# A change to a kernel

A Trainium2 kernel in raw Bass. Each change is traced through the code before it is run; then its result is given, and at the end why.

## The inputs

From the reference program:

~~~python
D_MODEL = 1024
BATCH = 1
SEQ = 1024
DEPTH = 1
DEC_BATCH = 8
DEC_SEQ = 1
PAST_LEN = 8192
PAGE_SIZE = 128
D_MIX = D_MODEL
D_CONV = D_MIX // 2
D_RET = D_MIX - D_CONV
RET_HEADS = 4
RET_HD = D_RET // RET_HEADS
CONV_WIDTH = 31
CONV_BUF = CONV_WIDTH - 1
RET_CHUNK = 128
ROPE_BASE = 10000.0
N_EXPERTS = 64
TOP_K = 6
N_GROUPS = 8
TOPK_GROUPS = 4
D_EXPERT = D_MODEL // 4
D_SHARED = D_EXPERT
ROUTED_SCALE = 2.5
MOE_BLOCK = 128
EPS = 1e-6
D_IN = 2 * D_CONV + 4 * D_RET
kernel_name = 'hybrid_conv_retention_moe_step'
F32 = jnp.float32
_drawn_inputs = setup_inputs
def setup_inputs(seed: int = 0) -> dict:
    key = jax.random.key(seed)
    ks = jax.random.split(key, 32)
    nrm = jax.random.normal
    D = D_MODEL
    return {
        'x_prompt': nrm(ks[0], (BATCH, SEQ, D), F32),
        'x_sample': nrm(ks[1], (DEC_BATCH, DEC_SEQ, D), F32),
        'c_prompt': nrm(ks[2], (BATCH, D), F32),
        'c_sample': nrm(ks[3], (DEC_BATCH, D), F32),
        'state_conv': 0.5 * nrm(ks[4], (DEPTH, DEC_BATCH, CONV_BUF, D_CONV), F32),
        'state_ret': 4.0 * nrm(ks[5], (DEPTH, DEC_BATCH, RET_HEADS, RET_HD, RET_HD), F32),
        'w_ada': 0.5 * D ** -0.5 * nrm(ks[6], (DEPTH, D, 6 * D), F32),
        'b_ada': 0.02 * nrm(ks[7], (DEPTH, 6 * D), F32),
        'g_mix': 1.0 + 0.02 * nrm(ks[8], (DEPTH, D), F32),
        'g_ffn': 1.0 + 0.02 * nrm(ks[9], (DEPTH, D), F32),
        'w_in': D ** -0.5 * nrm(ks[10], (DEPTH, D, D_IN), F32),
        'conv_w': CONV_WIDTH ** -0.5 * nrm(ks[11], (DEPTH, CONV_WIDTH, D_CONV), F32),
        'conv_b': 0.02 * nrm(ks[12], (DEPTH, D_CONV), F32),
        'conv_norm_g': 1.0 + 0.02 * nrm(ks[13], (DEPTH, D_CONV), F32),
        'conv_norm_b': 0.02 * nrm(ks[14], (DEPTH, D_CONV), F32),
        'ret_norm_g': 1.0 + 0.02 * nrm(ks[15], (DEPTH, D_RET), F32),
        'ret_norm_b': 0.02 * nrm(ks[16], (DEPTH, D_RET), F32),
        'w_out': D_MIX ** -0.5 * nrm(ks[17], (DEPTH, D_MIX, D), F32),
        'w_router': D ** -0.5 * nrm(ks[18], (DEPTH, D, N_EXPERTS), F32),
        'router_bias': 0.01 * nrm(ks[19], (DEPTH, N_EXPERTS), F32),
        'w1': D ** -0.5 * nrm(ks[20], (DEPTH, N_EXPERTS, D, D_EXPERT), F32),
        'w3': D ** -0.5 * nrm(ks[21], (DEPTH, N_EXPERTS, D, D_EXPERT), F32),
        'w2': D_EXPERT ** -0.5 * nrm(ks[22], (DEPTH, N_EXPERTS, D_EXPERT, D), F32),
        'ws1': D ** -0.5 * nrm(ks[23], (DEPTH, D, D_SHARED), F32),
        'ws3': D ** -0.5 * nrm(ks[24], (DEPTH, D, D_SHARED), F32),
        'ws2': D_SHARED ** -0.5 * nrm(ks[25], (DEPTH, D_SHARED, D), F32),
        'g_final': 1.0 + 0.02 * nrm(ks[26], (D,), F32),
    }
def setup_inputs(seed=0):
    import zlib
    import numpy as np
    out = dict(_drawn_inputs(seed))
    spreads = {}
    factors = {'g_mix': 2.864,
     'conv_norm_g': 4.073,
     'conv_norm_b': 6.124,
     'ret_norm_b': 5.031,
     'g_final': 7.669,
     'conv_b': 3.279,
     'ret_norm_g': 2.783}
    for name, (base, spread) in spreads.items():
        noise = np.random.default_rng([zlib.crc32(name.encode()), seed]).standard_normal(out[name].shape)
        drawn = base * np.exp(spread * noise) if base else spread * noise
        out[name] = __import__('jax').numpy.asarray(drawn.astype(out[name].dtype))
    for name, factor in factors.items():
        out[name] = (out[name] * factor).astype(out[name].dtype)
    return out
~~~

## The kernel

This version passes the check below. Parts that the changes do not touch are left out, as marked.

~~~python
import numpy as np
import concourse.bass as bass
import concourse.mybir as mybir
from concourse.alu_op_type import AluOpType as ALU
from contextlib import ExitStack
P = 128
D = 1024
KT = D // P
SEQ, NS = 1024, 8
TP = SEQ // P
NT = TP + 1
ROWS = NT * P
DC, DR, H, HD = 512, 512, 4, 128
CT = DC // P
CW = 31
PAST = 8192
NE, NG, PER, TOPG, TOPK = 64, 8, 8, 4, 6
DE = 256
FT = DE // P
# ... lines 20 to 22 left out
MAXBLK = -(-(TOKENS * TOPK + NE * (P - 1)) // P)
# ... lines 24 to 27 left out
RING = 4
WE = KT * 2 * DE + FT * D
# ... lines 30 to 42 left out
    def at(self, base):
        self.base, self.k = base, 0
def build(nc, t, out):
    with ExitStack() as ctx:
        def sb(name, shape, dt=F32):
            return ctx.enter_context(nc.sbuf_tensor(name, shape, dt))
        def sem(name):
            return ctx.enter_context(nc.semaphore(name))
# ... lines 51 to 54 left out
        h_scaled, h_ready, x_posed, hT_ready, ub_done, ua_done, uq_done, uk_done, uv_done, ug_done, sig_ready = (
            sem(n) for n in "h_scaled h_ready x_posed hT_ready ub_done ua_done uq_done uk_done uv_done ug_done sig_ready".split())
        glu_ready, q_rot, k_rot, v_ready, sg_ready, glu_posed, win_ready, q_posed, qT_ready, k_posed, kT_ready = (
            sem(n) for n in "glu_ready q_rot k_rot v_ready sg_ready glu_posed win_ready q_posed qT_ready k_posed kT_ready".split())
        scores_done, sm_ready, kd_ready, ret_done, S_ready, conv_ready, win_shifted, sum1_done, cen_ready = (
            sem(n) for n in "scores_done sm_ready kd_ready ret_done S_ready conv_ready win_shifted sum1_done cen_ready".split())
        sq_ready, sum2_done, std_c, cnorm_ready, catA_part, gn_var, gn_std, gn_ready, ret_ready, ret_posed = (
            sem(n) for n in "sq_ready sum2_done std_c cnorm_ready catA_part gn_var gn_std gn_ready ret_ready ret_posed".split())
        catB_ready, wout_done, y_gated, x2_ready, norm2_ssq, norm2_std, x2_stored, h2_ready, h2_stored, h2_posed = (
            sem(n) for n in "catB_ready wout_done y_gated x2_ready norm2_ssq norm2_std x2_stored h2_ready h2_stored h2_posed".split())
        h2T_ready, router_done, score_ready, topk_done, cvec_in, cvec_posed, cvec_ready, glu_last_out = (
            sem(n) for n in "h2T_ready router_done score_ready topk_done cvec_in cvec_posed cvec_ready glu_last_out".split())
        newconv_out, newret_out, s0_in, sconv_in, cs_posed, cs_half, s_cross_done, crossT_ready, cross_posed = (
            sem(n) for n in "newconv_out newret_out s0_in sconv_in cs_posed cs_half s_cross_done crossT_ready cross_posed".split())
        sret_ready, vmask_ready, state_mm, state_upd, tri_in, pairs_ready, pos_done, pad_ready, table_filled = (
            sem(n) for n in "sret_ready vmask_ready state_mm state_upd tri_in pairs_ready pos_done pad_ready table_filled".split())
        dest_ready, slots_out, slot_in, slot_posed, slot_ready, blk_ready, blkrow_posed, blkrow_ready, shw_in = (
            sem(n) for n in "dest_ready slots_out slot_in slot_posed slot_ready blk_ready blkrow_posed blkrow_ready shw_in".split())
        xg_in, xg_posed, xgT_ready, h_done, silu_ready, hid_ready, hid_posed, hidT_ready, y_done, y_evac = (
            sem(n) for n in "xg_in xg_posed xgT_ready h_done silu_ready hid_ready hid_posed hidT_ready y_done y_evac".split())
        ysh_stored, w_ready, finv_in, x3_ready, fin_ssq, fin_std, dve_step, conv3_ready, pool_step = (
# ... lines 76 to 85 left out
        h2_rows = scratch("h2_rows", (ROWS, D))
        y_rows = scratch("y_rows", (ROWS * 8, D))
        slot_tab = scratch("slot_tab", (NSLOT, 1))
        W = sb("W", [P, KT * 3072 + KT * D])
        ada_w = [W[:, 12288 + 4096 * r:16384 + 4096 * r].rearrange("p (k n) -> p k n", k=KT) for r in range(3)]
        mod_sb = W[0:9, 24576:24576 + 6 * D]
# ... lines 92 to 107 stand in the diff
        fin = [W[:, 16384 + D * r:17408 + D * r] for r in range(2)]
        ident = sb("ident", [P, P])
# ... lines 110 to 116 left out
        w_rt = sb("w_rt", [P, KT, NE])
# ... lines 118 to 127 left out
        sig = sb("sig", [P, DC])
        junk = sig[:, :].bitcast(BF16)
# ... lines 130 to 132 left out
        k_r = sb("k_r", [P, DR])
        k_d = sb("k_d", [P, DR])
        v_t = sb("v_t", [P, DR])
        sg = sb("sg", [P, DR])
        win = sb("win", [P, CT, CW - 1 + P])
        qT = sb("qT", [P, H, P])
        kT = sb("kT", [P, H, P])
        sm = sb("sm", [P, H, P])
        S = sb("S", [P, H, HD])
# ... lines 142 to 144 left out
        h2T = cat
        xr = sb("xr", [P, D])
# ... lines 147 to 151 left out
        eps_c = sb("eps_c", [P, 1])
# ... lines 153 to 156 left out
        ssq1, std1, rstd1, ssq2, std2, rstd2 = (st[:, i:i + 1] for i in range(6))
# ... lines 158 to 160 left out
        sc_t, sel, top8s = tk[:, 0:64], tk[:, 64:128], tk[:, 128:192]
# ... lines 162 to 166 left out
        U = [ctx.enter_context(nc.psum_tensor(f"U{i}", [P, 512], F32)) for i in range(2)]
        X = ctx.enter_context(nc.psum_tensor("X", [P, D], F32))
        T0 = ctx.enter_context(nc.psum_tensor("T0", [P, 512], F32))
        R = ctx.enter_context(nc.psum_tensor("R", [P, D], F32))
        R2 = ctx.enter_context(nc.psum_tensor("R2", [P, 512], F32))
        Xk = X[:, :].rearrange("p (k n) -> p k n", k=KT)
        T4 = T0[:, :].rearrange("p (h n) -> p h n", h=4)
        inner, cross = (R[:, 512 * i:512 * i + 512].rearrange("p (h n) -> p h n", h=H) for i in range(2))
# ... lines 175 to 181 stand in the diff
        cnt_i = k_r[:, 256:320].bitcast(I32)
        dest = k_d[:, 0:NE]
        dst_f = v_t[:, 0:8]
        dst_i = qT[:, 0, 0:NT * 8].bitcast(I32).rearrange("p (t k) -> p t k", t=NT)
        slot_val = qT[:, 3, 0:NT * 8].rearrange("p (t k) -> p t k", t=NT)
        slot_row, pad_row, tri_f = cv[:, 0, :], cv[:, 1, :], cv[:, 2, :]
        tri_bf, ones_bf = (cv[:, 3, 64 * i:64 * i + 64].bitcast(BF16) for i in range(2))
# ... lines 189 to 195 left out
        pos_last = R2[:, 0:NE]
        count = R2[:, NE:2 * NE]
        gt_f, g_fin = mods[:, 0, :], mods[:, 1, :]
        y_of = y_rows.rearrange("(t p k) d -> t p k d", p=P, k=8)
# ... lines 200 to 208 left out
        def _(sp):
# ... lines 210 to 254 left out
            def store_route(m):
                sp.wait_ge(x2_ready, m + 1)
                sp.dma_start(x2_rows[bass.ds(m * P, P), :], xr[:, :]).then_inc(x2_stored, 16)
                sp.wait_ge(h2_ready, m + 1)
                sp.dma_start(h2_rows[bass.ds(m * P, P), :], xr[:, :]).then_inc(h2_stored, 16)
# ... lines 260 to 280 left out
            sp.dma_start(mods[0:NS, 0, :], mod_rows[1:9, D:2 * D]).then_inc(smod1_in, 16)
            sp.dma_start(mods[0:NS, 1, :], mod_rows[1:9, 0:D]).then_inc(smod1_in, 16)
            load_next(TP - 1)
            store_route(TP - 3)
            load_residual(TP - 2)
# ... lines 286 to 301 stand in the diff
                sp.dma_start(o[:, :, 0, :],
                             t["w1"][0][one].rearrange("a (k p) n -> p (a k) n", p=P)).then_inc(ring_in[r], 16)
                sp.dma_start(o[:, :, 1, :],
# ... lines 305 to 312 stand in the diff
            sp.dma_start(out["new_ret_prompt"][0, 0].rearrange("h d e -> d h e"), S[:, :, :]).then_inc(newret_out, 16)
            sp.wait_ge(y_gated, TP)
            sp.dma_start(mods[0:NS, 2, :], mod_rows[1:9, 2 * D:3 * D]).then_inc(smod2_in, 16)
            store_route(TP - 1)
            sp.dma_start(mods[0:NS, 3, :],
                         mod_rows[1:9, 4 * D:5 * D]).then_inc(smod3_in, 16)
            sp.dma_start(mods[0:NS, 4, :], mod_rows[1:9, 3 * D:4 * D]).then_inc(smod3_in, 16)
            load_residual(TP)
# ... lines 321 to 350 stand in the diff
            store_shared(NT - 2)
            store_shared(NT - 1)
# ... lines 353 to 358 left out
            with sp.Fori(1, NE // RING) as g:
                for r in range(RING):
                    before = sp.value_load(pend_i[0:1, bass.ds((g - 1) * RING + r, 1)], min_val=0, max_val=MAXBLK)
                    sp.wait_ge(y_done, before + NT)
# ... lines 363 to 401 left out
        def _(pe):
# ... lines 403 to 425 left out
            def project(i, g, done, free, n):
                pe.wait_ge(free, n)
# ... lines 428 to 430 left out
            def four(src, done, free, n, ready, m, bank=T4):
                pe.wait_ge(ready, m)
                pe.wait_ge(free, n)
# ... lines 434 to 436 left out
            def norm_sum(src, done, ready, n):
                pe.wait_ge(ready, n)
# ... lines 439 to 444 stand in the diff
                if tail:
                    four(q_r, q_posed, win_ready, j + 1, q_rot, j + 1)
                if front:
                    pe.wait_ge(hT_ready, i + 1)
# ... lines 449 to 460 left out
                if tail and prompt:
# ... lines 462 to 466 left out
                    pe.wait_ge(h2_ready, j)
# ... lines 468 to 475 left out
                if tail and not prompt:
                    pe.wait_ge(kT_ready, j + 1)
                    pe.wait_ge(s0_in, 16 * NS)
# ... lines 479 to 485 stand in the diff
                        last = tr(cross[0:NS, h, :], crossT[:, h, :], ident[:, :])
                    last.then_inc(cross_posed, 1)
                    pe.wait_ge(vmask_ready, 1)
                    for n in range(2 * H):
                        h, half = n // 2, n % 2
                        pe.wait_ge(state_upd, floor(n - 1))
# ... lines 492 to 498 stand in the diff
                    for c in range(CT):
                        pe.wait_ge(cs_half, 2 * (c))
                        for r in range(2):
                            last = tr(T0[:, 128 * r:128 * r + 120], sconv[0:120, r, P * c:P * c + P], ident[0:120, 0:120])
                        last.then_inc(cs_posed, 1)
                    pe.wait_ge(cs_half, 2 * (CT))
# ... lines 505 to 515 stand in the diff
                    norm_sum(cv, sum1_done, conv_ready, j + 1)
# ... lines 517 to 527 stand in the diff
                if front:
                    project(i, GK, uk_done, q_rot, i + 1)
                if nxt:
# ... lines 531 to 543 left out
            pe.wait_ge(win_in, 16 * KT)
# ... lines 545 to 549 left out
            body(1, route=False)
            with pe.Fori(2, TP) as i:
# ... lines 552 to 568 stand in the diff
                for c in range(KT):
                    last = tr(Xk[:, c, :], xgs[r][:, P * c:P * c + P], ident[:, :])
                last.then_inc(xg_posed, 1)
            def up(n, weights):
                pe.wait_ge(xgT_ready, n + 1)
# ... lines 574 to 576 left out
            def hidden_trans(n):
                pe.wait_ge(hid_ready, n + 1)
                for f in range(FT):
                    last = tr(T0[:, P * f:P * f + P], hid[:, P * f:P * f + P], ident[:, :])
                last.then_inc(hid_posed, 1)
            def down(n, weights):
                pe.wait_ge(hidT_ready, n + 1)
                pe.wait_ge(y_evac, n)
                for half in range(2):
                    for f in range(FT):
                        at = KT * 2 * DE + D * f + 512 * half
# ... lines 588 to 604 stand in the diff
            down(NT - 2, shw)
            hidden_trans(NT - 1)
            down(NT - 1, shw)
            pe.wait_ge(dest_ready, NT)
            pe.wait_ge(slot_in, 16)
            tr(U[0][:, 0:P], slot_row, ident[:, :]).then_inc(slot_posed, 1)
            pe.wait_ge(blk_ready, 1)
            mm(U[0][0:1, P:2 * P], blk_f, ident[:, :], start=True, stop=True).then_inc(blkrow_posed, 1)
# ... lines 613 to 638 left out
        def _(act):
# ... lines 640 to 643 left out
            nc.scalar.activation(hT[:, :, 0:9], X[:, 0:16 * KT].rearrange("p (k n) -> p k n", k=KT)[:, :, 0:9],
                                 ACT.Copy).then_inc(cT_ready, 1)
            act.wait_ge(cT_ready, 1)
            def norm1(i):
                act.wait_ge(x_in, 16 * (i + 1))
                act.wait_ge(glu_ready, i)
                nc.scalar.activation(junk, x_t[:, :], ACT.Square, accum_out=ssq1).then_inc(norm1_ssq, 1)
# ... lines 651 to 653 left out
                nc.scalar.activation(std1, ssq1, ACT.Sqrt, scale=1.0 / D, bias=eps_c[:, 0:1]).then_inc(norm1_std, 1)
                act.wait_ge(norm1_std, i + 1)
            def hT_copy(i):
# ... lines 657 to 662 stand in the diff
                    act.wait_ge(q_posed, j + 1)
# ... lines 664 to 676 stand in the diff
                    act.wait_ge(sig_ready, i + 1)
                if tail:
                    act.wait_ge(k_posed, j + 1)
                    nc.scalar.activation(kT[:, :, :], T4, ACT.Copy).then_inc(kT_ready, 1)
                    act.wait_ge(kT_ready, j + 1)
                if front:
                    act.wait_ge(uv_done, i + 1)
                    act.wait_ge(ret_done, i)
                    nc.scalar.activation(v_t[:, :], U[0][:, :], ACT.Copy).then_inc(v_ready, 1)
# ... lines 686 to 689 left out
                if tail and not prompt:
                    act.wait_ge(s_cross_done, 1)
                    nc.scalar.activation(crossT, R[:, 0:H * NS].rearrange("p (h b) -> p h b", h=H),
                                         ACT.Copy).then_inc(crossT_ready, 1)
                    act.wait_ge(crossT_ready, 1)
                    for c in range(CT):
                        act.wait_ge(cs_posed, c + 1)
                        for r in range(2):
                            nc.scalar.activation(cbuf[:, c, 4 * r:4 * r + 4, 0:CW - 1],
                              T0[:, 128 * r:128 * r + 120].rearrange("p (b w) -> p b w", b=4), ACT.Copy).then_inc(
                                  cs_half, 1)
                            act.wait_ge(cs_half, 2 * c + r + 1)
                if tail:
                    act.wait_ge(gn_var, j + 1)
# ... lines 704 to 720 stand in the diff
                    act.wait_ge(std_c, j + 1)
                if front:
                    act.wait_ge(ug_done, i + 1)
                    act.wait_ge(ret_ready, i)
                    nc.scalar.activation(sg[:, :], U[0][:, :], ACT.Silu).then_inc(sg_ready, 1)
                    act.wait_ge(sg_ready, i + 1)
                if tail:
                    act.wait_ge(cnorm_ready, j + 1)
                    act.wait_ge(router_done, m + 1)
                    for c in range(CT):
                        nc.scalar.activation(cat[:, c, :], cv[:, c, :], ACT.Silu, scale=cvec[:, CT + c:CT + c + 1],
                                             bias=cvec[:, 2 * CT + c:2 * CT + c + 1]).then_inc(catA_part, 1)
# ... lines 733 to 740 left out
                if tail:
                    act.wait_ge(ret_posed, j + 1)
                    nc.scalar.activation(cat[:, CT:, :], R24, ACT.Copy).then_inc(catB_ready, 1)
# ... lines 744 to 747 left out
            body(0, tail=False, route=False)
            body(1, route=False)
            with act.Fori(2, TP) as i:
# ... lines 751 to 757 stand in the diff
            def blk_silu(n):
# ... lines 759 to 767 stand in the diff
                blk_T(n + 1)
# ... lines 769 to 790 left out
        def _(dve):
            v = nc.vector
            own = Steps(dve, dve_step)
# ... lines 794 to 850 left out
            def residual(m):
                dve.wait_ge(wout_done, m + 1)
                if isinstance(m, int) and m == TP:
                    dve.wait_ge(smod2_in, 16)
                v.tensor_tensor(R[:, :], R[:, :], gt_m, ALU.mult).then_inc(y_gated, 1)
                dve.wait_ge(y_gated, m + 1)
                dve.wait_ge(xr_in, 16 * (m + 1))
                v.tensor_tensor(xr[:, :], R[:, :], xr[:, :], ALU.add).then_inc(x2_ready, 1)
                dve.wait_ge(x2_ready, m + 1)
            def norm2(m):
                dve.wait_ge(norm2_std, m + 1)
                link(v.reciprocal(rstd2, std2))
                if isinstance(m, int) and m == TP:
                    dve.wait_ge(smod3_in, 32)
                link(v.scalar_tensor_tensor(R[:, :], xr[:, :], rstd2, A_f, ALU.mult, ALU.mult))
                dve.wait_ge(x2_stored, 16 * (m + 1))
                v.tensor_tensor(xr[:, :], R[:, :], B_f, ALU.add).then_inc(h2_ready, 1)
                dve.wait_ge(h2_ready, m + 1)
            def top_k(m):
                dve.wait_ge(score_ready, m + 1)
                g3 = [P, NG, PER]
                link(v.tensor_tensor(sel, sc_t, bias_r[:, :], ALU.add))
                v.memset(scrap[:, :], 0.0)
                for g in range(NG):
                    ins = v.max(top8s[:, PER * g:PER * g + PER], sel[:, PER * g:PER * g + PER])
                link(ins)
                tops = top8s.rearrange("p (g e) -> p g e", g=NG)
                link(v.tensor_tensor(gsum, tops[:, :, 0], tops[:, :, 1], ALU.add))
                this, other = bc(gsum, g3), gsum.unsqueeze(1).to_broadcast(g3)
                pa, pb = (x.rearrange("p (g e) -> p g e", g=NG) for x in (pair_a, pair_b))
                v.tensor_tensor(pa, other, this, ALU.is_gt)
                link(v.tensor_tensor(pb, other, this, ALU.is_equal))
                link(v.tensor_tensor(pb, pb, lt[:, :, :], ALU.mult))
                link(v.tensor_tensor(pa, pa, pb, ALU.add))
                link(v.tensor_reduce(rank, pa, AX.X, ALU.add))
                link(v.tensor_scalar(keep, rank, float(TOPG), None, ALU.is_lt))
                link(v.tensor_scalar(pen, keep, BIG, -BIG, ALU.mult, ALU.add))
                s3 = sel.rearrange("p (g e) -> p g e", g=NG)
                link(v.tensor_tensor(s3, s3, bc(keep, g3), ALU.mult))
                link(v.tensor_tensor(s3, s3, bc(pen, g3), ALU.add))
                v.memset(scrap[:, :], 0.0)
                link(v.max(t8, sel))
                th = t8[:, TOPK - 1:TOPK]
                link(v.tensor_scalar(pair_a, sel, th, None, ALU.is_gt))
                link(v.tensor_reduce(ngt, pair_a, AX.X, ALU.add))
                v.tensor_scalar(need, ngt, -1.0, float(TOPK), ALU.mult, ALU.add)
                link(v.tensor_scalar(pair_b, sel, th, None, ALU.is_equal))
                link(v.tensor_tensor_scan(top8s, ones64[:, :], pair_b, 0.0, ALU.mult, ALU.add))
                link(v.scalar_tensor_tensor(pair_b, top8s, need, pair_b, ALU.is_le, ALU.mult))
                link(v.tensor_tensor(pick, pair_a, pair_b, ALU.add))
                v.tensor_tensor(wfull, pick, sc_t, ALU.mult)
                link(v.tensor_tensor_scan(top8s, ones64[:, :], pick, 0.0, ALU.mult, ALU.add))
                link(v.tensor_reduce(wsum, wfull, AX.X, ALU.add))
                link(v.reciprocal(wrec, wsum))
                own.add(v.tensor_scalar(wfull, wfull, wrec, 2.5, ALU.mult, ALU.mult))
                link(v.tensor_tensor(top8s, top8s, pick, ALU.mult))
                if isinstance(m, int) and m == TP:
                    v.tensor_copy(mk_all[0:NS, TP, :], top8s[0:NS, :])
                else:
                    v.tensor_copy(mk_all[:, bass.ds(m, 1), :].rearrange("p a e -> p (a e)"), top8s)
            def weights_by_k(m):
                o6 = w6[:, TP, :] if isinstance(m, int) and m == TP else w6[:, bass.ds(m, 1), :].rearrange("p a k -> p (a k)")
                dve.wait_ge(sum2_done, min(m + 2, NT) if isinstance(m, int) else m + 2)
                six = [P, TOPK, NE]
                link(v.tensor_tensor(eq_k, top8s.unsqueeze(1).to_broadcast(six), bc(kconst[:, 0:TOPK], six), ALU.is_equal))
                link(v.tensor_tensor(eq_k, eq_k, wfull.unsqueeze(1).to_broadcast(six), ALU.mult))
                v.tensor_reduce(o6, eq_k, AX.X, ALU.add).then_inc(topk_done, 1)
                dve.wait_ge(topk_done, m + 1)
            def body(i, front=True, tail=True, route=True, nxt=True):
# ... lines 920 to 941 left out
                if tail and prompt:
# ... lines 943 to 951 left out
                    for h in range(H):
                        ins = v.scalar_tensor_tensor(S[:, h, :], S[:, h, :], float(GAMMA[h] ** P), R24[:, h, :], ALU.mult, ALU.add)
                    link(ins)
                    ins = v.tensor_tensor(o_t[:, :, :], o_t[:, :, :], inner, ALU.add)
                    ins.then_inc(S_ready, 1)
                    dve.wait_ge(S_ready, j + 1)
                if tail and not prompt:
                    link(v.tensor_tensor(qk_prod, q_r[:, :].rearrange("p (h d) -> p h d", h=H),
                                         k_r[:, :].rearrange("p (h d) -> p h d", h=H), ALU.mult))
                    link(v.tensor_reduce(qk, qk_prod, AX.X, ALU.add))
                    link(v.tensor_scalar(qk, qk, HD ** -0.5, None, ALU.mult))
# ... lines 963 to 969 stand in the diff
                    link(v.tensor_tensor(qk_prod[0:NS], vh, bc(qk[0:NS, :], n3), ALU.mult))
                    dve.wait_ge(cross_posed, 1)
                    link(v.tensor_tensor(o_t[0:NS], cross[0:NS], bc(s_dec[0:NS, :], n3), ALU.mult))
                    v.tensor_tensor(o_t[0:NS], o_t[0:NS], qk_prod[0:NS], ALU.add).then_inc(sret_ready, 1)
                    dve.wait_ge(sret_ready, 1)
# ... lines 975 to 983 stand in the diff
                    dve.wait_ge(catA_part, 4 * (j))
                    link(v.tensor_copy(cbuf[:, :, :, CW - 1], win[:, :, CW - 1:CW - 1 + NS]))
                    for c in range(CT):
                        link(v.tensor_tensor(cprod, cbuf[:, c], cw[:, c, :].unsqueeze(1).to_broadcast([P, NS, CW]), ALU.mult))
                        link(v.tensor_reduce(cv[:, c, 0:NS], cprod, AX.X, ALU.add))
                        ins = v.tensor_scalar(cv[:, c, 0:NS], cv[:, c, 0:NS], cvec[:, c:c + 1], None, ALU.add)
                        if c < CT - 1:
                            link(ins)
                    ins.then_inc(conv_ready, 1)
                    dve.wait_ge(conv_ready, j + 1)
                    dve.wait_ge(sret_ready, 1)
                if tail:
                    for h in range(H):
                        ins = v.bn_stats(bn[:, h, :], o_t[:, h, :])
                    link(ins)
                    v.memset(scrap[:, :], 0.0)
                    for h in range(H):
                        ins = v.bn_aggr(mv[:, h, :], bn[:, h, :])
# ... lines 1002 to 1037 left out
                if front:
                    dve.wait_ge(uk_done, i + 1)
# ... lines 1040 to 1042 left out
            before = own.base + own.k
            with dve.Fori(2, TP - 1) as i:
                own.at((i - 2) * DVE_LOOP + before)
                body(i)
                assert own.k == DVE_LOOP, own.k
            own.at(before + DVE_LOOP * (TP - 3))
# ... lines 1049 to 1056 stand in the diff
            v.memset(ones_bf, 1.0)
# ... lines 1058 to 1063 stand in the diff
            link(v.tensor_scalar(cnt_i, cnt_i, 7, None, ALU.arith_shift_right))
            link(v.tensor_copy(nblk, cnt_i))
# ... lines 1066 to 1073 left out
            v.tensor_scalar(blk_f, blk_f, float(NE - 1), None, ALU.min).then_inc(blk_ready, 1)
            dve.wait_ge(blk_ready, 1)
            def slots(i):
                it = bass.ds(i, 1)
                pos = pos_last if isinstance(i, int) and i == TP else U[0][:, bass.ds(i * NE, NE)]
                six = [P, TOPK, NE]
                v.tensor_tensor(eq_k, mk_all[:, it, :].to_broadcast(six), bc(kconst[:, 0:TOPK], six), ALU.is_equal)
                link(v.tensor_tensor(dest, pos, pbase, ALU.add))
                link(v.tensor_tensor(eq_k, eq_k, dest.unsqueeze(1).to_broadcast(six), ALU.mult))
# ... lines 1083 to 1119 stand in the diff
            v.tensor_scalar(tok_i, slot_i, 3, None, ALU.arith_shift_right).then_inc(slot_ready, 1)
            dve.wait_ge(slot_ready, 1)
# ... lines 1122 to 1127 stand in the diff
                b = 2 * g + r
                blk_hid(b + NT)
# ... lines 1130 to 1256 left out
GAMMA = [1.0 - 2.0 ** (-5.0 - h) for h in range(H)]
# ... lines 1258 to 1294 left out
~~~

## The check

Each version is built for the chip and then run in the instruction-level simulator with its race detector on. The run must end, and the outputs must be finite and agree with the reference within bounds. A version can fail by a data race, a semaphore race, a deadlock, NaN or inf, wrong values, a read of memory that it has not written, or a refusal by the build. The simulator fills memory that was never written with NaN and refuses most reads of bytes that still belong to an earlier tile.

## Change 1, to the kernel above

~~~diff
--- before.py
+++ after.py
@@ -92,16 +92,17 @@
         gains = W[0:9, 24576 + 6 * D:24576 + 8 * D]
         w_in = W[:, 0:KT * 3072].rearrange("p (k n) -> p k n", k=KT)
         w_out = W[:, KT * 3072:KT * 4096].rearrange("p (k n) -> p k n", k=KT)
-        S0 = W[:, 12288:16384].rearrange("p (b h e) -> p b h e", b=NS, h=H)
-        vmask = W[0:NS, 16384:20480].rearrange("p (b n) -> p b n", b=NS)
-        cbuf = W[:, 20480:20480 + CT * NS * CW].rearrange("p (c b w) -> p c b w", c=CT, b=NS)
-        cprod = W[:, 21504:21504 + NS * CW].rearrange("p (b w) -> p b w", b=NS)
-        crossT = W[:, 21760:21760 + H * NS].rearrange("p (h b) -> p h b", h=H)
-        qk = W[:, 21800:21800 + H]
-        qk_prod = W[:, 22016:22528].rearrange("p (h d) -> p h d", h=H)
-        sconv = W[:, 22528:22528 + 2 * DC].rearrange("p (r n) -> p r n", r=2)
-        ring = W[:, 0:RING * WE].rearrange("p (r w) -> p r w", r=RING)
-        shw = W[:, RING * WE:RING * WE + WE]
+        late = W[:, 12288:24576].rearrange("p (k n) -> p k n", k=KT // 2)
+        S0 = late[:, :, 0:1024].rearrange("p k (c h e) -> p k c h e", c=2, h=H)
+        sconv = late[:, 0:2, 1024:1024 + DC]
+        vmask = late[0:NS, :, 2048:3072].rearrange("p k (c n) -> p k c n", c=2)
+        cbuf = late[:, 2, 1024:1024 + CT * NS * CW].rearrange("p (c b w) -> p c b w", c=CT, b=NS)
+        cprod = late[:, 3, 1024:1024 + NS * CW].rearrange("p (b w) -> p b w", b=NS)
+        crossT = late[:, 3, 1280:1280 + H * NS].rearrange("p (h b) -> p h b", h=H)
+        qk = late[:, 3, 1320:1320 + H]
+        qk_prod = late[:, 3, 1400:1912].rearrange("p (h d) -> p h d", h=H)
+        shw = W[:, 0:WE]
+        ring = W[:, WE:(RING + 1) * WE].rearrange("p (r w) -> p r w", r=RING)
         xg_b, y_sb_b = (W[:, (RING + 1) * WE + D * i:(RING + 1) * WE + D * i + D] for i in range(2))
         yk = [W[:, 7168 * r:7168 * (r + 1)].rearrange("p (k n) -> p k n", k=7) for r in range(2)]
         x2f = [W[:, 14336 + D * r:15360 + D * r] for r in range(2)]
@@ -175,7 +176,7 @@
         R24 = R2[:, :].rearrange("p (h n) -> p h n", h=4)
         xg, xgT, y_sb = x_t, hT, xr
         xgs, y_sbs = (xg[:, :], xg_b), (y_sb[:, :], y_sb_b)
-        hsil, hid = sig[:, 0:DE], sig[:, DE:2 * DE]
+        hsil, hid = sg[:, 0:DE], sg[:, DE:2 * DE]
         hidT = glu[:, 0:DE].rearrange("p (f n) -> p f n", f=FT)
         pairs = q_r[:, 0:NT * NE // 2].bitcast(BF16).rearrange("p (t e) -> p t e", t=NT)
         cnt_f, nblk, pend, pbase = (k_r[:, 64 * i:64 * i + 64] for i in range(4))
@@ -286,16 +287,18 @@
             sp.wait_ge(glu_ready, TP)
             sp.dma_start(out["new_conv_prompt"][0, 0], glu[P - CW + 1:P, :]).then_inc(glu_last_out, 16)
             load_rope(TP - 1)
+            sp.wait_ge(ub_done, NT)
+            sp.wait_ge(ua_done, NT)
+            for b in range(NS):
+                sp.dma_start(S0[:, b // 2, b % 2, :, :], t["state_ret"][0][b].rearrange("h d e -> d h e")).then_inc(s0_in, 16)
+            sp.wait_ge(uq_done, NT)
+            for r in range(2):
+                sp.dma_start(sconv[0:120, r, :],
+                             t["state_conv"][0][4 * r:4 * r + 4].rearrange("b w n -> (b w) n")).then_inc(sconv_in, 16)
             sp.dma_start(out["new_conv_sample"][0][:, 0:CW - 2, :],
                          t["state_conv"][0][:, 1:CW - 1, :]).then_inc(newconv_out, 16)
             store_route(TP - 2)
             load_residual(TP - 1)
-            sp.wait_ge(uk_done, NT)
-            for r in range(2):
-                sp.dma_start(sconv[0:120, r, :],
-                             t["state_conv"][0][4 * r:4 * r + 4].rearrange("b w n -> (b w) n")).then_inc(sconv_in, 16)
-            for b in range(NS):
-                sp.dma_start(S0[:, b, :, :], t["state_ret"][0][b].rearrange("h d e -> d h e")).then_inc(s0_in, 16)
             def load_expert(e, r):
                 o = ring[:, r, 0:KT * 2 * DE].rearrange("p (k x n) -> p k x n", k=KT, x=2)
                 one = bass.ds(e, 1)
@@ -305,8 +308,16 @@
                              t["w3"][0][one].rearrange("a (k p) n -> p (a k) n", p=P)).then_inc(ring_in[r], 16)
                 sp.dma_start(ring[:, r, KT * 2 * DE:].rearrange("p (f n) -> p f n", f=FT),
                              t["w2"][0][one].rearrange("a (f p) n -> p (a f) n", p=P)).then_inc(ring_in[r], 16)
+            sp.wait_ge(uk_done, NT)
+            o = shw[:, 0:KT * 2 * DE].rearrange("p (k x n) -> p k x n", k=KT, x=2)
+            sp.dma_start(o[:, :, 0, :], t["ws1"][0].rearrange("(k p) n -> p k n", p=P)).then_inc(shw_in, 16)
+            sp.dma_start(o[:, :, 1, :], t["ws3"][0].rearrange("(k p) n -> p k n", p=P)).then_inc(shw_in, 16)
+            sp.dma_start(shw[:, KT * 2 * DE:].rearrange("p (f n) -> p f n", f=FT),
+                         t["ws2"][0].rearrange("(f p) n -> p f n", p=P)).then_inc(shw_in, 16)
             load_expert(0, 0)
-            load_expert(1, 1)
+            sp.wait_ge(x_posed, NT)
+            sp.wait_ge(h2_stored, 16)
+            sp.dma_start(xg[:, :], h2_rows[0:P, :]).then_inc(xg_in, 16)
             sp.wait_ge(glu_ready, NT)
             sp.dma_start(out["new_conv_sample"][0][:, CW - 2, :], glu[0:NS, :]).then_inc(newconv_out, 16)
             sp.wait_ge(S_ready, TP)
@@ -321,30 +332,24 @@
             sp.wait_ge(state_upd, 2 * H)
             for b in range(NS):
                 sp.dma_start(out["new_ret_sample"][0, b].rearrange("h d e -> d h e"),
-                             S0[:, b, :, :]).then_inc(newret_out, 16)
+                             S0[:, b // 2, b % 2, :, :]).then_inc(newret_out, 16)
             sp.wait_ge(newret_out, 16 * (NS + 1))
             sp.wait_ge(wout_done, NT)
-            o = shw[:, 0:KT * 2 * DE].rearrange("p (k x n) -> p k x n", k=KT, x=2)
-            sp.dma_start(o[:, :, 0, :], t["ws1"][0].rearrange("(k p) n -> p k n", p=P)).then_inc(shw_in, 16)
-            sp.dma_start(o[:, :, 1, :], t["ws3"][0].rearrange("(k p) n -> p k n", p=P)).then_inc(shw_in, 16)
-            sp.dma_start(shw[:, KT * 2 * DE:].rearrange("p (f n) -> p f n", f=FT),
-                         t["ws2"][0].rearrange("(f p) n -> p f n", p=P)).then_inc(shw_in, 16)
-            store_route(TP)
-            sp.wait_ge(h2_stored, 16 * NT)
             sp.dma_start(tri_f, t["tri"]).then_inc(tri_in, 16)
             sp.dma_start(slot_val, t["slot_val"]).then_inc(tri_in, 16)
             sp.wait_ge(pad_ready, 1)
             sp.dma_start(slot_tab.rearrange("(b r) a -> b (r a)", r=P), pad_row).then_inc(table_filled, 16)
-            sp.dma_start(xg[:, :], h2_rows[0:P, :]).then_inc(xg_in, 16)
-            load_expert(2, 2)
-            load_expert(3, 3)
             def load_rows(n):
                 sp.wait_ge(xg_posed, n)
                 sp.dma_start(xg[:, :], h2_rows[bass.ds(n * P, P), :]).then_inc(xg_in, 16)
             def store_shared(n):
                 sp.wait_ge(y_evac, n + 1)
-                sp.dma_start(y_of[bass.ds(n, 1), :, 6, :].rearrange("a p d -> (a p) d"), y_sb[:, :]).then_inc(ysh_stored, 16)
+                sp.dma_start(y_of[bass.ds(n, 1), :, 6, :].rearrange("a p d -> (a p) d"), y_sb_b).then_inc(ysh_stored, 16)
             load_rows(1)
+            store_route(TP)
+            for r in range(1, RING):
+                load_expert(r, r)
+            sp.wait_ge(h2_stored, 16 * NT)
             with sp.Fori(1, NT - 1) as n:
                 load_rows(n + 1)
                 store_shared(n - 1)
@@ -439,6 +444,18 @@
                 for c in range(CT):
                     last = mm(T0[:, 0:P], mean_w[:, :], src[:, c, :], start=c == 0, stop=c == CT - 1)
                 last.then_inc(done, 1)
+            def rows2_trans(m, free, n):
+                pe.wait_ge(h2_ready, m + 1)
+                pe.wait_ge(free, n)
+                for k in range(KT):
+                    last = tr(Xk[:, k, :], xr[:, P * k:P * k + P], ident[:, :])
+                last.then_inc(h2_posed, 1)
+            def router(m, n):
+                pe.wait_ge(h2T_ready, m + 1)
+                pe.wait_ge(S_ready, n)
+                for k in range(KT):
+                    last = mm(R2[:, 0:NE], h2T[:, k, :], w_rt[:, k, :], start=k == 0, stop=k == KT - 1)
+                last.then_inc(router_done, 1)
             def body(i, front=True, tail=True, route=True, nxt=True):
                 j, m = i - 1, i - 2
                 prompt = not (isinstance(j, int) and j == TP)
@@ -479,7 +496,7 @@
                     pe.wait_ge(h2_ready, j)
                     for h in range(H):
                         for b in range(NS):
-                            last = mm(R[:, h * NS + b:h * NS + b + 1], S0[:, b, h, :], qT[:, h, b:b + 1], start=True, stop=True)
+                            last = mm(R[:, h * NS + b:h * NS + b + 1], S0[:, b // 2, b % 2, h, :], qT[:, h, b:b + 1], start=True, stop=True)
                     last.then_inc(s_cross_done, 1)
                     pe.wait_ge(crossT_ready, 1)
                     for h in range(H):
@@ -492,7 +509,7 @@
                         if n == 0:
                             pe.wait_ge(v_ready, NT)
                             pe.wait_ge(sg_ready, NT)
-                        mm(U[n % 2][:, :], k_r[0:NS, P * h:P * h + P], vmask[:, 4 * half:4 * half + 4, P * h:P * h + P],
+                        mm(U[n % 2][:, :], k_r[0:NS, P * h:P * h + P], vmask[:, 2 * half:2 * half + 2, :, P * h:P * h + P],
                            start=True, stop=True).then_inc(state_mm, 1)
                     pe.wait_ge(kT_ready, NT)
                     pe.wait_ge(sconv_in, 32)
@@ -505,11 +522,7 @@
                 if front:
                     project(i, GQ, uq_done, glu_ready, i + 1)
                 if route:
-                    pe.wait_ge(h2_ready, m + 1)
-                    pe.wait_ge(hT_ready, min(i + 1, NT) if isinstance(i, int) else i + 1)
-                    for k in range(KT):
-                        last = tr(Xk[:, k, :], xr[:, P * k:P * k + P], ident[:, :])
-                    last.then_inc(h2_posed, 1)
+                    rows2_trans(m, hT_ready, min(i + 1, NT) if isinstance(i, int) else i + 1)
                 if tail:
                     pe.wait_ge(conv3_ready, j + 1)
                     pe.wait_ge(sm_ready, min(j + 1, TP) if isinstance(j, int) else j + 1)
@@ -517,11 +530,7 @@
                 if front:
                     project(i, GG, ug_done, v_ready, i + 1)
                 if route:
-                    pe.wait_ge(h2T_ready, m + 1)
-                    pe.wait_ge(S_ready, min(i, TP) if isinstance(i, int) else i)
-                    for k in range(KT):
-                        last = mm(R2[:, 0:NE], h2T[:, k, :], w_rt[:, k, :], start=k == 0, stop=k == KT - 1)
-                    last.then_inc(router_done, 1)
+                    router(m, min(i, TP) if isinstance(i, int) else i)
                 if tail:
                     pe.wait_ge(cen_ready, j + 1)
                     norm_sum(sq, sum2_done, sq_ready, j + 1)
@@ -552,17 +561,6 @@
                 body(i)
             body(TP, nxt=False)
             body(TP + 1, front=False, nxt=False)
-            body(TP + 2, front=False, tail=False, nxt=False)
-            pe.wait_ge(pairs_ready, 1)
-            pe.wait_ge(score_ready, NT)
-            for i in range(NT):
-                o = U[0][:, NE * i:NE * i + NE] if i < TP else pos_last
-                for j in range(i):
-                    mm(o, ones_bf, pairs[:, j, :], start=j == 0, stop=False)
-                mm(o, tri_bf, pairs[:, i, :], start=i == 0, stop=True)
-            for j in range(NT):
-                last = mm(count, ones_bf, pairs[:, j, :], start=j == 0, stop=j == NT - 1)
-            last.then_inc(pos_done, 1)
             def rows_trans(n, arrived, k, r=0):
                 pe.wait_ge(arrived, k)
                 pe.wait_ge(xgT_ready, n)
@@ -588,17 +586,32 @@
                         last = mm(R[:, 512 * half:512 * half + 512], hidT[:, f, :], weights[:, at:at + 512],
                                   start=f == 0, stop=f == FT - 1)
                 last.then_inc(y_done, 1)
+            def positions():
+                pe.wait_ge(pairs_ready, 1)
+                pe.wait_ge(score_ready, NT)
+                for i in range(NT):
+                    o = U[0][:, NE * i:NE * i + NE] if i < TP else pos_last
+                    for j in range(i):
+                        mm(o, ones_bf, pairs[:, j, :], start=j == 0, stop=False)
+                    mm(o, tri_bf, pairs[:, i, :], start=i == 0, stop=True)
+                for j in range(NT):
+                    last = mm(count, ones_bf, pairs[:, j, :], start=j == 0, stop=j == NT - 1)
+                last.then_inc(pos_done, 1)
             pe.wait_ge(shw_in, 48)
+            pe.wait_ge(h2T_ready, TP)
             rows_trans(0, xg_in, 16)
             up(0, shw)
+            rows2_trans(TP, xgT_ready, 1)
+            hidden_trans(0)
+            router(TP, TP)
             rows_trans(1, xg_in, 32)
-            hidden_trans(0)
             def shared(n):
                 up(n, shw)
                 rows_trans(n + 1, xg_in, 16 * n + 32)
                 down(n - 1, shw)
                 hidden_trans(n)
             shared(1)
+            positions()
             with pe.Fori(2, NT - 1) as n:
                 shared(n)
             up(NT - 1, shw)
@@ -657,6 +670,22 @@
                 act.wait_ge(x_posed, i + 1)
                 nc.scalar.activation(hT[:, :, :], Xk, ACT.Copy).then_inc(hT_ready, 1)
                 act.wait_ge(hT_ready, i + 1)
+            def norm2(m, n):
+                act.wait_ge(x2_ready, m + 1)
+                act.wait_ge(glu_ready, n)
+                nc.scalar.activation(junk, xr[:, :], ACT.Square, accum_out=ssq2).then_inc(norm2_ssq, 1)
+                act.wait_ge(norm2_ssq, m + 1)
+                act.wait_ge(norm2_ssq, m + 1)
+                nc.scalar.activation(std2, ssq2, ACT.Sqrt, scale=1.0 / D, bias=eps_c[:, 0:1]).then_inc(norm2_std, 1)
+                act.wait_ge(norm2_std, m + 1)
+            def h2T_copy(m):
+                act.wait_ge(h2_posed, m + 1)
+                nc.scalar.activation(h2T[:, :, :], Xk, ACT.Copy).then_inc(h2T_ready, 1)
+                act.wait_ge(h2T_ready, m + 1)
+            def score(m):
+                act.wait_ge(router_done, m + 1)
+                nc.scalar.activation(sc_t, R2[:, 0:NE], ACT.Sigmoid).then_inc(score_ready, 1)
+                act.wait_ge(score_ready, m + 1)
             def body(i, front=True, tail=True, route=True, nxt=True):
                 j, m = i - 1, i - 2
                 if tail:
@@ -664,13 +693,7 @@
                     nc.scalar.activation(qT[:, :, :], T4, ACT.Copy).then_inc(qT_ready, 1)
                     act.wait_ge(qT_ready, j + 1)
                 if route:
-                    act.wait_ge(x2_ready, m + 1)
-                    act.wait_ge(glu_ready, min(i, NT) if isinstance(i, int) else i)
-                    nc.scalar.activation(junk, xr[:, :], ACT.Square, accum_out=ssq2).then_inc(norm2_ssq, 1)
-                    act.wait_ge(norm2_ssq, m + 1)
-                    act.wait_ge(norm2_ssq, m + 1)
-                    nc.scalar.activation(std2, ssq2, ACT.Sqrt, scale=1.0 / D, bias=eps_c[:, 0:1]).then_inc(norm2_std, 1)
-                    act.wait_ge(norm2_std, m + 1)
+                    norm2(m, min(i, NT) if isinstance(i, int) else i)
                 if front:
                     act.wait_ge(ub_done, i + 1)
                     nc.scalar.activation(sig[:, :], U[0][:, :], ACT.Sigmoid).then_inc(sig_ready, 1)
@@ -704,17 +727,13 @@
                     nc.scalar.activation(gstd[:, :], mv[:, :, 1], ACT.Sqrt, bias=eps_c[:, 0:1]).then_inc(gn_std, 1)
                     act.wait_ge(gn_std, j + 1)
                 if route:
-                    act.wait_ge(h2_posed, m + 1)
-                    nc.scalar.activation(h2T[:, :, :], Xk, ACT.Copy).then_inc(h2T_ready, 1)
-                    act.wait_ge(h2T_ready, m + 1)
+                    h2T_copy(m)
                 if tail:
                     act.wait_ge(cen_ready, j + 1)
                     nc.scalar.activation(sq, cv[:, :, :], ACT.Square).then_inc(sq_ready, 1)
                     act.wait_ge(sq_ready, j + 1)
                 if route:
-                    act.wait_ge(router_done, m + 1)
-                    nc.scalar.activation(sc_t, R2[:, 0:NE], ACT.Sigmoid).then_inc(score_ready, 1)
-                    act.wait_ge(score_ready, m + 1)
+                    score(m)
                 if tail:
                     act.wait_ge(sum2_done, j + 1)
                     nc.scalar.activation(T0[:, P:2 * P], T0[:, 0:P], ACT.Sqrt, bias=eps_c[:, 0:1]).then_inc(std_c, 1)
@@ -751,7 +770,6 @@
                 body(i)
             body(TP, nxt=False)
             body(TP + 1, front=False, nxt=False)
-            body(TP + 2, front=False, tail=False, nxt=False)
             def blk_T(n):
                 act.wait_ge(xg_posed, n + 1)
                 nc.scalar.activation(xgT[:, :, :], Xk, ACT.Copy).then_inc(xgT_ready, 1)
@@ -759,9 +777,12 @@
                 act.wait_ge(h_done, n + 1)
                 act.wait_ge(hid_ready, n)
                 nc.scalar.activation(hsil, U[1][:, 0:DE], ACT.Silu).then_inc(silu_ready, 1)
-            act.wait_ge(h2_posed, NT)
             blk_T(0)
+            norm2(TP, NT)
+            h2T_copy(TP)
+            act.wait_ge(ret_ready, NT)
             blk_silu(0)
+            score(TP)
             blk_T(1)
             with act.Fori(1, NT - 1) as n:
                 blk_silu(n)
@@ -963,7 +984,7 @@
                     dve.wait_ge(v_ready, NT)
                     vh = v_t[0:NS, :].rearrange("p (h d) -> p h d", h=H)
                     for b in range(NS):
-                        ins = v.tensor_scalar(vmask[:, b, :], v_t[0:NS, :], ident[0:NS, b:b + 1], None, ALU.mult)
+                        ins = v.tensor_scalar(vmask[:, b // 2, b % 2, :], v_t[0:NS, :], ident[0:NS, b:b + 1], None, ALU.mult)
                     ins.then_inc(vmask_ready, 1)
                     dve.wait_ge(vmask_ready, 1)
                     n3 = [NS, H, HD]
@@ -975,9 +996,11 @@
                     for n in range(2 * H):
                         h, half = n // 2, n % 2
                         dve.wait_ge(state_mm, n + 1)
-                        sl = S0[:, 4 * half:4 * half + 4, h, :]
-                        v.scalar_tensor_tensor(sl, sl, float(GAMMA[h]), U[n % 2][:, :].rearrange("p (b e) -> p b e", b=4),
-                                               ALU.mult, ALU.add).then_inc(state_upd, 1)
+                        new = U[n % 2][:, :].rearrange("p (k c e) -> p k c e", k=2, c=2)
+                        for k in range(2):
+                            sl = S0[:, 2 * half + k, :, h, :]
+                            ins = v.scalar_tensor_tensor(sl, sl, float(GAMMA[h]), new[:, k], ALU.mult, ALU.add)
+                        ins.then_inc(state_upd, 1)
                         dve.wait_ge(state_upd, n + 1)
                     dve.wait_ge(cs_half, 2 * (CT))
                     dve.wait_ge(win_ready, NT)
@@ -1049,8 +1072,26 @@
             body(TP - 1)
             body(TP, nxt=False)
             body(TP + 1, front=False, nxt=False)
-            body(TP + 2, front=False, tail=False, nxt=False)
-            dve.wait_ge(topk_done, NT)
+            def blk_hid(n):
+                dve.wait_ge(silu_ready, n + 1)
+                v.tensor_tensor(hid, U[1][:, DE:2 * DE], hsil, ALU.mult).then_inc(hid_ready, 1)
+            def blk_hidT(n):
+                dve.wait_ge(hid_posed, n + 1)
+                v.tensor_copy(hidT, T0[:, 0:DE].rearrange("p (f n) -> p f n", f=FT)).then_inc(hidT_ready, 1)
+            def blk_y(n, stored, k, r=0):
+                dve.wait_ge(y_done, n + 1)
+                dve.wait_ge(stored, k)
+                v.tensor_copy(y_sbs[r], R[:, :]).then_inc(y_evac, 1)
+            def shared(n):
+                blk_hid(n)
+                blk_y(n - 1, ysh_stored, 16 * n - 16, 1)
+                blk_hidT(n)
+            residual(TP)
+            norm2(TP)
+            blk_hid(0)
+            blk_hidT(0)
+            top_k(TP)
+            weights_by_k(TP)
             dve.wait_ge(tri_in, 32)
             dve.wait_ge(q_posed, NT)
             dve.wait_ge(catA_part, 4 * NT)
@@ -1058,6 +1099,7 @@
             link(v.tensor_copy(tri_bf, tri_f))
             v.tensor_scalar(pairs, mk_all[:, :, :], 0.0, None, ALU.is_gt).then_inc(pairs_ready, 1)
             dve.wait_ge(pairs_ready, 1)
+            shared(1)
             dve.wait_ge(pos_done, 1)
             link(v.tensor_scalar(cnt_f, count, float(P - 1), None, ALU.add))
             link(v.tensor_copy(cnt_i, cnt_f))
@@ -1083,37 +1125,20 @@
                 link(v.tensor_reduce(dst_f[:, 0:TOPK], eq_k, AX.X, ALU.add))
                 v.tensor_copy(dst_i[:, it, 0:TOPK].rearrange("p a k -> p (a k)"), dst_f[:, 0:TOPK]).then_inc(dest_ready, 1)
                 dve.wait_ge(dest_ready, i + 1)
-            def blk_hid(n):
-                dve.wait_ge(silu_ready, n + 1)
-                v.tensor_tensor(hid, U[1][:, DE:2 * DE], hsil, ALU.mult).then_inc(hid_ready, 1)
-            def blk_hidT(n):
-                dve.wait_ge(hid_posed, n + 1)
-                v.tensor_copy(hidT, T0[:, 0:DE].rearrange("p (f n) -> p f n", f=FT)).then_inc(hidT_ready, 1)
-            def blk_y(n, stored, k, r=0):
-                dve.wait_ge(y_done, n + 1)
-                dve.wait_ge(stored, k)
-                v.tensor_copy(y_sbs[r], R[:, :]).then_inc(y_evac, 1)
-            dve.wait_ge(h2_stored, 16 * NT)
             slots(0)
-            blk_hid(0)
-            blk_hidT(0)
-            def shared(n):
-                slots(n)
-                blk_hid(n)
-                blk_y(n - 1, ysh_stored, 16 * n - 16)
-                blk_hidT(n)
-            shared(1)
+            slots(1)
             before = own.base + own.k
-            with dve.Fori(2, NT - 1) as n:
-                own.at((n - 2) * 3 + before)
+            with dve.Fori(2, NT // 2 + 1) as n:
+                own.at((n - 2) * 6 + before)
+                slots(2 * n - 2)
+                slots(2 * n - 1)
                 shared(n)
-                assert own.k == 3
-            own.at(before + 3 * (NT - 3))
+                assert own.k == 6, own.k
+            own.at(before + 6 * (NT // 2 - 1))
             slots(TP)
-            blk_hid(NT - 1)
-            blk_y(NT - 2, ysh_stored, 16 * (NT - 2))
-            blk_hidT(NT - 1)
-            blk_y(NT - 1, ysh_stored, 16 * (NT - 1))
+            with dve.Fori(NT // 2 + 1, NT) as n:
+                shared(n)
+            blk_y(NT - 1, ysh_stored, 16 * (NT - 1), 1)
             dve.wait_ge(slot_posed, 1)
             dve.wait_ge(blkrow_posed, 1)
             link(v.tensor_copy(slot_i, U[0][:, 0:P]))
@@ -1122,6 +1147,7 @@
             v.tensor_copy(blk_e, U[0][0:1, P:2 * P]).then_inc(blkrow_ready, 1)
             dve.wait_ge(blkrow_ready, 1)
             dve.wait_ge(blkrow_ready, 1)
+            dve.wait_ge(h2_stored, 16 * NT)
             last = dve.value_load(pend_i[0:1, NE:], min_val=MINPAIR - 1, max_val=MAXPAIR - 1)
             dve.wait_ge(ysh_stored, 16 * NT)
             def routed(g, r, first=False):
~~~

### Trace

1. Hunks in order.
- H1: the scratch views move inside `late = W[:, 12288:24576]` (4 rows of 3072). `shw` becomes W[0:6144] and `ring` W[6144:30720], with WE = 8·512 + 2·1024 = 6144.
- H2: `hsil, hid` move from `sig` to `sg`.
- H3: S0 loads now wait on `ub_done`, `ua_done`; sconv loads wait on `uq_done`.
- H4: shw loads and `load_expert(0, 0)` come after `uk_done`; the first `xg` load comes early.
- H5: S0 store is reindexed; `store_shared` reads `y_sb_b`; `store_route(TP)` and experts 1..3 move after `load_rows(1)`.
- H6 to H10 (PE): `rows2_trans` and `router` are factored out; S0 and vmask are reindexed.
- H11, H12 (PE): `body(TP + 2)` is removed; `positions()` and the last routing are interleaved with the shared expert.
- H13 to H17 (ACT): the same factoring; the tail is reordered.
- H18, H19 (DVE): vmask and the state update are reindexed.
- H20 to H23 (DVE): the tail is reordered; two `slots` per trip; the `h2_stored` wait moves.

2. Layout. `late` row k is `w_in` k-tile 4+k.
- S0 takes columns 0:1024 of each row. sconv, cbuf (ends 1024+992 = 2016), cprod, crossT, qk and qk_prod (ends 1912) lie in 1024:2048 without overlap. vmask takes 2048:3072.
- shw plus ring slot 0 cover W[0:12288], k-tiles 0..3. The ring ends at 30720, where `xg_b` starts.
- Slot 3 (24576:30720) overlaps `w_out`. Its load follows `wout_done >= NT`. Slots 1 and 2 follow `newret_out >= 144`, which follows `state_upd >= 8`.

3. Do the early loads hit weight columns still in use?
- Projection order in the body is b, a, GQ, GG, GK, with v before GG (`project(i, GG, ug_done, v_ready, …)`).
- S0 overwrites columns 0:1024 after `ua_done` and `ub_done` reach NT, which fits a and b owning the first 1024 of D_IN.
- sconv overwrites 1024:1536 after `uq_done >= NT`, which fits q.
- The values of GQ, GK, GG are left out.
- shw overwrites every column of k-tiles 0..1 after `uk_done >= NT`. GK is the last projection. The Trainium skill, "TensorE: Matmul & The Clock Gate", states that matmuls start and end in program order, so all projections are finished.
- DVE and ACT writes of cbuf, cprod, qk_prod and vmask are in body(TP+1), after `dve.wait_ge(uk_done, i + 1)` of body(TP) and ACT's `k_posed` wait.

4. Reindexing. b = 4·half + 2k + c gives b//2 = 2·half + k and b%2 = c. `vmask[:, 2*half:2*half+2, :, …]` streams in (k, c, e) order, 512 columns, three free dims. `new[:, k]` matches `S0[:, 2*half+k, :, h, :]`, both [128, 2, 128], with one PSUM input. The arithmetic is unchanged.

5. Early `xg` load. `xg` is `x_t`. The wait `x_posed >= NT` follows the last use of x_t through norm1 and the transposes. `h2_stored >= 16` is already implied: `store_route(TP - 2)` waited `h2_ready`, and that follows later residual loads. `load_rows(1)` reads rows 128:256. `load_residual` is left out; it overwrites `xr` and its waits on `h2_stored` cannot be quoted.

6. Bank X order on PE: rows_trans(0), rows2_trans(TP), rows_trans(1).
- rows_trans(0) follows `pe.wait_ge(h2T_ready, TP)`, so ACT's eighth copy is complete.
- rows2_trans(TP) waits `xgT_ready >= 1`, so blk_T(0) has read X.
- rows_trans(1) follows `router(TP, TP)`, which waits `h2T_ready >= 9`.
- Removing `act.wait_ge(h2_posed, NT)` is safe for X since blk_T(0) waits `xg_posed >= 1`. `hT` was last read by the projections, before `uk_done`.

7. Is there a cycle at the tail?
- PE rows_trans(0) needs `xg_in >= 16`. SP issues that after `uk_done` and `x_posed`, both from body(TP) or earlier.
- ACT blk_T(0), then norm2(8) needs `x2_ready >= 9`: DVE residual(TP) needs `wout_done >= 9`, `smod2_in` and `xr_in`, all issued before SP's `state_upd` wait.
- DVE norm2(TP) needs `x2_stored >= 144` from `store_route(TP)`. SP reaches it after `pad_ready` (producer left out) and `load_rows(1)` (`xg_posed >= 1`, given).
- PE rows2_trans, then hidden_trans(0) needs `hid_ready >= 1`. ACT runs h2T_copy(8), then blk_silu(0); DVE blk_hid(0) follows norm2. No cycle.
- router(8), score(8), top_k(8), then `pairs_ready`.
- PE shared(1): `rows_trans(2)` needs `xg_in >= 48` from the SP loop trip n = 1, after `h2_stored >= 144`. `down(0)`, then `hidden_trans(1)` needs DVE `shared(1)`, placed after `pairs_ready` and before `pos_done`. positions() then runs. The printed waits close.

8. Bank R. DVE residual and norm2 use `R` as scratch. down(0) waits `hidT_ready >= 1`, raised by blk_hidT(0), after `dve.wait_ge(h2_ready, m + 1)`. `eq_k` is declared in left-out lines. weights_by_k(TP) now runs while PE may run up(1) (U[1]), rows_trans (X) and down(0) (R). Its wait on `sum2_done` suggests an alias of `sq`, whose memory is not printed.

9. `sg` as hsil/hid. ACT waits `ret_ready >= NT` before blk_silu(0), closing Pool's last read of `sg`. `junk` (on `sig`) no longer collides with hsil. `hidT` on `glu`: the DMA `glu[0:NS, :]` to `new_conv_sample` increments `newconv_out`. The Trainium skill, "DMA: Bandwidth & Descriptors", says only a completion semaphore orders a DMA. No printed line waits on `newconv_out` before blk_hidT(0), in either version; DVE lines 1002 to 1037 are left out, and the position of blk_hidT(0) relative to that DMA gains no new unordered path.

10. R2 and U[0]. router(8) writes R2[:, 0:64]; positions() overwrites it after `score_ready >= NT`. R2 was last read by h-posed `catB_ready` copy, which precedes `wout_done`. U[0] positions are read by slots; the later `tr(U[0]…)` waits `dest_ready >= NT`. T0 for hidden_trans(0) follows `hid_ready`, after the DVE tail of body(9); hidden_trans(1) follows down(0), whose `hidT_ready >= 1` closes the read.

11. Slot loop. NT // 2 + 1 = 5: n = 2, 3, 4 give slots 2..7; with slots 0, 1 and TP that is 9, `dest_ready` ending at 9. Each slots has three links, so 6 per trip and 18 = 6·(4−1). shared runs n = 1, 2..4, 5..8. blk_y(n−1) waits `ysh_stored >= 16(n−1)`: 0 for n = 1, 112 for n = 8, 128 for the last. store_shared(n) waits `y_evac >= n+1`. One store is in flight at a time.

12. `y_sb_b` is written by blk_y(0) before store_shared(0) reads it. It lies at 31744:32768, inside `w_out`, last read before `wout_done >= 9`, which DVE waited in residual. `xr` as `y_sb` for routed blocks is covered by the moved `h2_stored >= 144`. Routed lines naming `shw` or slots are left out.

13. Weighing. No printed path shows a certain fault. The riskiest new accesses are S0 and sconv landing in live `w_in` columns, closed by the `ub_done`, `ua_done` and `uq_done` waits, and weights_by_k beside PE's shared work. A race there remains possible. The forecast is a pass.

Verdict before the run: it passes the check (chance of passing: 62 in 100).

### Result

The version deadlocked.

~~~text
DeadlockException: Deadlock detected!
simulate(): machine quiescent with 9 timeline(s) still parked — deadlock:
  Core 0: DVE waits for SP, SP waits for PE, PE waits for DVE.
  The program has branches, so an instruction said to be still to come may never run.
  Core 0: DVE is stuck at I-4041 (TensorTensor, kernel.py:888): x2_stored (Sem169) is 96 and must be >= 112. SP I-201 (DMACopy, kernel.py:258) would add 16, but comes 3 instructions after I-197, where SP is stuck; 2 more instructions would add to it.
  Core 0: SP is stuck at I-197 (DMACopy, kernel.py:296): uq_done (Sem128) is 8 and must be >= 9. PE I-1160 (Matmult, kernel.py:434) would add 1, but comes 23 instructions after I-1135, where PE is stuck.
  Core 0: PE is stuck at I-1135 (EventSemaphore, just before kernel.py:486): sm_ready (Sem145) is 7 and must be >= 8. DVE I-4081 (TensorTensor, kernel.py:968) would add 1, but comes 21 instructions after I-4041, where DVE is stuck.
  Core 0: PL is stuck at I-5572 (TensorTensor, kernel.py:1209): gn_ready (Sem160) is 7 and must be >= 8. DVE I-4143 (TensorScalarPtr, kernel.py:1039) would add 1, but comes 61 instructions after I-4041, where DVE is stuck; 1 more instruction would add to it.
  Core 0: ACT is stuck at I-2398 (Activation, kernel.py:708): ret_done (Sem147) is 7 and must be >= 8. PE I-1151 (Matmult, kernel.py:491) would add 1, bu
~~~

## Trying a fix

DVE stands in `norm2(6)` at `dve.wait_ge(x2_stored, 16 * (m + 1))`, with 96 of 112. The seventh store belongs to `store_route(TP - 2)`, three instructions behind SP, which is stuck at `uq_done` 8 of 9. That is the change's `sp.wait_ge(uq_done, NT)`. PE raises the ninth count with `project(i, GQ, uq_done, ...)` of `body(TP)`, 23 instructions after its own stop at `sm_ready` 7 of 8. DVE raises that count 21 instructions after its stop, so the ring closes. PL and ACT are stalled behind it; ACT's text is cut off. One repair is to issue the seventh store before that wait and still guard the live q columns. Moving the wait and sconv loads behind `load_residual(TP - 1)` does both. `ub_done` and `ua_done` were passed, so the S0 loads can stay.

~~~diff
--- before.py
+++ after.py
@@ -292,12 +292,12 @@
             for b in range(NS):
                 sp.dma_start(S0[:, b // 2, b % 2, :, :], t["state_ret"][0][b].rearrange("h d e -> d h e")).then_inc(s0_in, 16)
+            sp.dma_start(out["new_conv_sample"][0][:, 0:CW - 2, :],
+                         t["state_conv"][0][:, 1:CW - 1, :]).then_inc(newconv_out, 16)
+            store_route(TP - 2)
+            load_residual(TP - 1)
             sp.wait_ge(uq_done, NT)
             for r in range(2):
                 sp.dma_start(sconv[0:120, r, :],
                              t["state_conv"][0][4 * r:4 * r + 4].rearrange("b w n -> (b w) n")).then_inc(sconv_in, 16)
-            sp.dma_start(out["new_conv_sample"][0][:, 0:CW - 2, :],
-                         t["state_conv"][0][:, 1:CW - 1, :]).then_inc(newconv_out, 16)
-            store_route(TP - 2)
-            load_residual(TP - 1)
             def load_expert(e, r):
                 o = ring[:, r, 0:KT * 2 * DE].rearrange("p (k x n) -> p k x n", k=KT, x=2)
~~~

SP now reaches the seventh store without the ninth GQ projection, so DVE can go on, raise `sm_ready` and release PE. The unpatched kernel waited for the later `uk_done >= NT` at this same place, so waiting for `uq_done` there asks for less. No count or space changes. The remaining risk is what the deadlock hid: the reordered tail, the left-out producer of `pad_ready`, and scratch aliases beside the shared expert. Those weigh less than the closed ring. Chance of passing: 77 in 100.

The patched version passed the check.

The run confirms that the deadlock is gone and that no second fault shows in the simulator; the patched version was not run on a chip. The patch cures the fault and adds no wait. It gives up issuing the sconv loads ahead of `store_route(TP - 2)` and `load_residual(TP - 1)`; they still precede the `uk_done` wait. Both calls still stand behind the `ub_done` and `ua_done` waits, which the deadlocked run had passed.

## Why change 1 failed

The rule comes from the code: SP passes its waits and DMAs in the order written, so a wait holds back every later line. Before the change, the `uk_done` wait and both groups of loads stood after `store_route(TP - 2)` and `load_residual(TP - 1)`, so that store never depended on a projection of PE's `body(TP)`.

A chip would hang too (not run): the Trainium skill, "Debugging Trainium Hangs", names unsatisfiable semaphore waits as a cause of hangs.

The trace in hindsight. Step 1 listed H3 as "sconv loads wait on `uq_done`" and missed that `store_route(TP - 2)` now stands behind that wait. Step 3 tested the wait only as protection of `w_in`. Step 7 began its cycle search at `rows_trans(0)`: "SP issues that after `uk_done` and `x_posed`, both from body(TP)". It assumed that `body(TP)` completes, so its conclusion "The printed waits close" is false.

The printed lines were enough to find the cycle. PE has `pe.wait_ge(h2_ready, j)`, with j = 7 in `body(8)`, ahead of the GQ projection, and `h2_ready` reaches 7 only after `norm2(6)`. Step 13's "No printed path shows a certain fault" is therefore false.

Step 5's claim that `h2_stored >= 16` is already implied rests on `load_residual`, which is left out, so the printed code neither confirms nor refutes it. The explicit wait stands in front of that load, but a count of 16 shows that the first store has landed only if no later store's increments can fill it, and that also rests on left-out lines. Step 10's "h-posed" should read `ret_posed`. The race suspicions of steps 8 and 9 (`eq_k`, `newconv_out`) stand unchanged in the patched version, where the simulator reported nothing.

To carry over. When a change moves a wait earlier in a DMA-issuing engine's stream, list every store and load that now stands behind it. For each, follow with real counts whether the producer of the awaited value depends on that DMA's semaphore through another engine.
